# A change to a kernel

A Trainium2 kernel in Tile. Each change is traced through the code before it is run; then its result is given, and at the end why.

## The inputs

From the reference program:

~~~python
D_MODEL = 1024
BATCH = 1
SEQ = 1024
DEPTH = 1
DEC_BATCH = 8
DEC_SEQ = 4
PAST_LEN = 8192
PAGE_SIZE = 128
D_MIX = 2 * D_MODEL
POOL_WIDTH = D_MIX // 4
POOL_WINDOWS = (2, 4, 8, 16)
POOL_GROUPS = len(POOL_WINDOWS)
POOL_GDIM = POOL_WIDTH // POOL_GROUPS
POOL_BUF = max(POOL_WINDOWS) - 1
SSD_WIDTH = D_MIX // 2
SSD_HEAD_DIM = 64
SSD_HEADS = SSD_WIDTH // SSD_HEAD_DIM
SSD_GROUPS = 2
SSD_HPG = SSD_HEADS // SSD_GROUPS
SSD_STATE = 128
SSD_CHUNK = 128
SSD_GN = SSD_GROUPS * SSD_STATE
SSD_CONV_DIM = SSD_WIDTH + 2 * SSD_GN
CONV_WIDTH = 4
LRU_WIDTH = D_MIX // 4
LRU_HEADS = 8
LRU_HDIM = LRU_WIDTH // LRU_HEADS
LRU_C = 8.0
N_MEM = 256
MEM_HEADS = 4
MEM_HDIM = D_MODEL // MEM_HEADS
D_FF = -(-8 * D_MODEL // (3 * 256)) * 256
EPS = 1e-6
OFF_POOL = 0
OFF_Z = OFF_POOL + POOL_WIDTH
OFF_XBC = OFF_Z + SSD_WIDTH
OFF_DT = OFF_XBC + SSD_CONV_DIM
OFF_GATE = OFF_DT + SSD_HEADS
OFF_LRU = OFF_GATE + LRU_WIDTH
N_IN = OFF_LRU + LRU_WIDTH
F32 = jnp.float32
~~~

The reference program's inputs, by name, type and shape:

~~~text
x_prompt: float32 [1, 1024, 1024]
x_sample: float32 [8, 4, 1024]
mem_prompt: float32 [1, 256, 1024]
state_pool: float32 [1, 8, 15, 512]
state_ssd_conv: float32 [1, 8, 3, 1536]
state_ssd: float32 [1, 8, 16, 64, 128]
state_lru_conv: float32 [1, 8, 3, 512]
state_lru: float32 [1, 8, 512]
cache_mem_k: float32 [1, 8, 256, 4, 256]
cache_mem_v: float32 [1, 8, 256, 4, 256]
norm_mix: float32 [1, 1024]
w_in: float32 [1, 1024, 4112]
pool_w: float32 [1, 4, 128, 128]
pool_scale: float32 [1, 512]
ssd_conv_w: float32 [1, 4, 1536]
ssd_conv_b: float32 [1, 1536]
ssd_dt_bias: float32 [1, 16]
ssd_a_log: float32 [1, 16]
ssd_d: float32 [1, 16]
ssd_norm: float32 [1, 1024]
lru_conv_w: float32 [1, 4, 512]
lru_conv_b: float32 [1, 512]
lru_wa: float32 [1, 8, 64, 64]
lru_ba: float32 [1, 8, 64]
lru_wx: float32 [1, 8, 64, 64]
lru_bx: float32 [1, 8, 64]
lru_lambda: float32 [1, 512]
w_out: float32 [1, 2048, 1024]
norm_mem: float32 [1, 1024]
w_mem_q: float32 [1, 1024, 1024]
w_mem_k: float32 [1, 1024, 1024]
w_mem_v: float32 [1, 1024, 1024]
w_mem_o: float32 [1, 1024, 1024]
norm_ffn: float32 [1, 1024]
w_ffn_gate: float32 [1, 1024, 2816]
w_ffn_up: float32 [1, 1024, 2816]
w_ffn_down: float32 [1, 2816, 1024]
norm_final: float32 [1024]
~~~

## The kernel

This version passes the check below. Parts that the changes do not touch are left out, as marked.

~~~python
import heapq
import itertools
from contextlib import ExitStack
import concourse.bass as bass
import concourse.tile as tile
from concourse import mybir
from concourse._compat import with_exitstack
F32 = mybir.dt.float32
F32R = mybir.dt.float32r
AF = mybir.ActivationFunctionType
OP = mybir.AluOpType
PSUM = bass.MemoryType.PSUM
P = 128
SEQ, NB, NS = 1024, 8, 4
ST = NB * NS
T = SEQ + ST
CW = 352
NCH = 3
LASTP = SEQ - 2 * CW
DM = 1024
KD = DM // P
FF = 2816
FT = FF // P
NG, GK = 3, 3
F0 = NG * GK * 2
NB8 = ("B11", "B12", "B21", "B22", "T1", "T2", "T3", "T4")
LAST = ((0, 384), (384, 768), (768, T))
POOL_WINDOWS = (2, 4, 8, 16)
EPS = 1e-6
NCK = SEQ // P
CY = 15 + CW
TH = T // 2
HB = TH // 2
def _offsets():
    widths = dict(conv=16 * 5, pscale=4, gmix=8, gmem=8, gffn=8, gfin=8, gssd=8, dskip=8, alog=16, dtb=16,
                  lba=4, lbx=4, lam=4, lh0=32, sconv=288, lconv=96, icnt=64)
    out, at = {}, 0
    for k, w in widths.items():
        out[k] = (at, at + w)
        at += w
    return out, at
COFF, NCONST = _offsets()
MOFF = dict(tri=(0, 128), ident=(128, 256), tris=(256, 352), blk=(352, 448), bsel=(448, 456))
NMASK = 456
# ... lines 45 to 48 left out
NSMALL = _at
@with_exitstack
def hybrid_step(ctx, tc, xT, memT, consts_d, masks_d, wbd_d, poolw_d, spool_d, w_kv, w_xbc, w_dt, w_lg, w_pool, w_z, h0_d,
# ... lines 52 to 54 left out
    ctx.enter_context(tc.manual_schedule(engines={mybir.EngineType.PE, mybir.EngineType.SP}))
    cp = ctx.enter_context(tc.tile_pool(name="cp", bufs=1))
    wp = ctx.enter_context(tc.tile_pool(name="wp", bufs=2))
    sl = ctx.enter_context(tc.tile_pool(name="sl", bufs=28))
    ps_ = ExitStack()
    ps = ps_.enter_context(tc.tile_pool(name="ps", bufs=4, space=PSUM))
    dr = ctx.enter_context(tc.tile_pool(name="dr", bufs=1, space=bass.MemoryType.DRAM))
    cnt = [0]
    sm_bufs = 5
    def nm(s):
        cnt[0] += 1
        return f"{s}{cnt[0]}"
    def slot(dt=F32, name="s"):
        return sl.tile([P, T], dt, tag="slot", name=nm(name))
    now, queue = [0], []
    def spawn(gen):
        step(gen)
    def step(gen):
        n = next(gen, None)
        if n is not None:
            heapq.heappush(queue, (now[0] + n, next(order), gen))
    def tick():
        now[0] += 1
        while queue and queue[0][0] <= now[0]:
            step(heapq.heappop(queue)[2])
    def drain():
        while queue:
            tick()
    order = itertools.count()
    def mmps():
        return ps.tile([P, CW], F32, tag="mm", name=nm("mm"), bufs=3)
    def smps(shape=(P, 512), name="sm"):
        return ps.tile(list(shape), F32, tag="sm", name=nm(name), bufs=sm_bufs)
    def load_split(src, n, second):
        hi = wp.tile([P, n], F32R, tag="whi", name=nm("whi"), bufs=2, padded_shape=[P, 1024])
        lo = wp.tile([P, n], F32R, tag="wlo", name=nm("wlo"), bufs=2, padded_shape=[P, 1024])
        split_into(src, n, hi, lo, second)
        return hi, lo
    def split_into(src, n, hi, lo, second=nc.vector):
        for a in range(0, n, 512):
            b = min(a + 512, n)
            raw = wp.tile([P, b - a], F32, tag="wraw", name=nm("wraw"), bufs=3, padded_shape=[P, 512])
            nc.sync.dma_start(raw, src[:, a:b])
            nc.scalar.activation(hi[:, a:b], raw, AF.Copy)
            (second if a else nc.vector).tensor_tensor(lo[:, a:b], raw, hi[:, a:b].bitcast(F32), op=OP.subtract)
    def strips():
        lists = [(w_xbc[m], DM) for m in (8, 10, 0, 1, 2, 3, 9, 11, 4, 5, 6, 7)]
        lists += [(w_pool[g], DM) for g in range(4)]
        lists += [(w_lg[4 * j + t], DM) for t in range(4) for j in range(2)]
        lists += [(w_z[m], DM) for m in range(8)]
        mixers = len(lists)
        lists += [(w_out2[m], DM) for m in range(8)] + [(w_out1[m], DM) for m in range(8)]
        lists += [(w_q[m], DM) for m in range(8)]
        lists += [(w_o[0, m], 512) for m in range(8)]
        yield from one_ahead(lists, mixers)
    def one_ahead(lists, mixers=0):
        ahead = None
        for i, (s, n) in enumerate(lists):
            w, ahead = ahead, load_split(s, n, nc.gpsimd if i < mixers else nc.vector)
            if w is not None:
                yield w
        yield ahead
    weights = strips()
    def unit(out, w, xs, cols, kk):
        whi, wlo = w
        for k in range(kk):
            a, b = k * P, k * P + P
            xh, xl = xs[k]
            nc.tensor.matmul(out, whi[:, a:b], xh[:, cols], start=k == 0, stop=False)
            nc.tensor.matmul(out, whi[:, a:b], xl[:, cols], start=False, stop=False)
            nc.tensor.matmul(out, wlo[:, a:b], xh[:, cols], start=False, stop=k == kk - 1)
            if k == kk // 2 - 1:
                tick()
        tick()
    def ch(c):
        return slice(c * CW, (c + 1) * CW)
    cst = cp.tile([P, NCONST], F32, name="cst")
    msk = cp.tile([P, NMASK], F32, name="msk")
    ones = cp.tile([P, P], F32, name="ones")
    nc.vector.memset(ones, 1.0)
    def cc(name, i=None, n=1):
        a, b = COFF[name]
        return cst[:, a:b] if i is None else cst[:, a + i:a + i + n]
    def mk(name):
        a, b = MOFF[name]
        return msk[:, a:b]
# ... lines 141 to 143 left out
    sp = ctx.enter_context(tc.tile_pool(name="sp", bufs=2))
    def newton(r, v, q):
        nc.scalar.activation(q, v, AF.Sqrt)
        nc.vector.reciprocal(r, q)
        nc.vector.tensor_tensor(q, r, r, op=OP.mult)
        nc.vector.tensor_tensor(q, q, v, op=OP.mult)
        nc.vector.tensor_scalar(q, q, -0.5, 1.5, op0=OP.mult, op1=OP.add)
        nc.vector.tensor_tensor(r, r, q, op=OP.mult)
    ready = [True] * NCH
    def rstd(c, acc, rbc, n0=0, n1=2):
# ... lines 154 to 159 left out
        v = sp.tile([P, 3], F32, tag="nv", name=nm("nv"))
        r = sp.tile([P, 3], F32, tag="nr", name=nm("nr"))
        q = sp.tile([P, 3], F32, tag="nq", name=nm("nq"))
# ... lines 163 to 172 left out
    def scaled(c, fn):
        while not ready[c]:
            yield 1
        fn()
    def square_into(acc, src, first, tmp, eng=nc.gpsimd):
        if first:
            nc.scalar.activation(acc, src, AF.Square)
        else:
            nc.scalar.activation(tmp, src, AF.Square)
            eng.tensor_tensor(acc, acc, tmp, op=OP.add)
    def upair(hi, lo, src, gname, m, cols):
        nc.scalar.activation(hi[:, cols], src, AF.Copy, scale=cc(gname, m))
        nc.vector.scalar_tensor_tensor(lo[:, cols], src, cc(gname, m), hi[:, cols].bitcast(F32), op0=OP.mult, op1=OP.subtract)
    ya_dram = dr.tile([P, 8, T], F32, name="ya_dram")
    acs_dram = dr.tile([P, P], F32, name="acs_dram")
    h_dram = dr.tile([P, 8, T], F32, name="h_dram")
    hid_dram = dr.tile([P, FT // 2, 8, TH], F32, name="hid_dram")
    mx_ = ExitStack()
    tp = mx_.enter_context(tc.tile_pool(name="tp", bufs=2))
    sd = mx_.enter_context(tc.tile_pool(name="sd", bufs=1))
    outs = sd.tile([P, NSMALL], F32, name="outs")
    def so(name):
        a, b = SOFF[name]
        return outs[:, a:b]
    def token_rstd(acc, r, v, q):
        pv = smps(name="pv")
        for t in range(9):
            n = min(P, T - t * P)
            nc.tensor.matmul(pv[:n, t:t + 1], acc[:, t * P:t * P + n], ones[:, :1], start=True, stop=True)
        nc.gpsimd.memset(v, 1.0)
        nc.vector.tensor_scalar(v[:, :8], pv[:, :8], 1.0 / DM, EPS, op0=OP.mult, op1=OP.add)
        nc.vector.tensor_scalar(v[:ST, 8:], pv[:ST, 8:9], 1.0 / DM, EPS, op0=OP.mult, op1=OP.add)
        newton(r, v, q)
    kv_order = ExitStack()
    kv_order.enter_context(tc.manual_schedule(engines={mybir.EngineType.Activation, mybir.EngineType.DVE}))
# ... lines 208 to 210 left out
    raws = [slot(name="kvw")[:, :DM] for _ in range(6)]
    kvw = {}
    def issue(i, a=0, b=DM):
        nc.sync.dma_start(raws[i % 6][:, a:b], w_kv[i][:, a:b])
    def split(i, part=(0, DM)):
        if part[0] == 0:
            kvw[i] = slot(F32R, "kvh")[:, :DM], slot(F32R, "kvl")[:, :DM]
        b = slice(*part)
        hi, lo = (t[:, b] for t in kvw[i])
        nc.scalar.activation(hi, raws[i % 6][:, b], AF.Copy)
        nc.vector.tensor_tensor(lo, raws[i % 6][:, b], hi.bitcast(F32), op=OP.subtract)
    mem3 = memT.rearrange("(k p) m -> p k m", p=P)
    def load_mem(j, a, b):
        nc.sync.dma_start(mr[j][:, a:b], mem3[:, 4 * j + a:4 * j + b, :])
    def split_mem(j, a, b):
        for k in range(a, b, 2):
            e = min(k + 2, b)
            nc.scalar.activation(mhi[j][:, k:e], mr[j][:, k:e], AF.Copy)
            nc.vector.tensor_tensor(mlo[j][:, k:e], mr[j][:, k:e], mhi[j][:, k:e].bitcast(F32), op=OP.subtract)
# ... lines 230 to 250 left out
    def rstd_all():
        yield 0
        t9 = tp.tile([P, 27], F32, tag="cy", name="t9", bufs=5, padded_shape=[P, CY])
# ... lines 254 to 263 left out
    def norm_x(c):
        if c == 0:
            u.extend((slot(F32R, "uh"), slot(F32R, "ul")) for _ in range(KD))
        for k in range(KD):
            x, (hi, lo) = xs[k][:, ch(c)], u[k]
            nc.vector.scalar_tensor_tensor(x, x, cc("gmix", k), rb0[:, ch(c)], op0=OP.mult, op1=OP.mult)
            nc.scalar.activation(hi[:, ch(c)], x, AF.Copy)
            (nc.gpsimd if k % 2 else nc.vector).tensor_tensor(lo[:, ch(c)], x, hi[:, ch(c)].bitcast(F32), op=OP.subtract)
    def beside(i):
        if 0 <= i - 1 < KD:
            x = slot(name="x")
            nc.sync.dma_start(x, xT[(i - 1) * P:(i - 1 + 1) * P, :])
            xs.append(x)
        if i + 5 < 16:
            issue(i + 5)
        if i + 1 < 16:
            split(i + 1)
        k = i - 1 - 2
        if 0 <= k < KD:
            square_into(acc, xs[k], k == 0, slot(name="sq") if k else None, nc.vector if k > 4 else nc.gpsimd)
        if k == KD - 1 + 2:
            spawn(rstd_all())
    for m in range(8):
        beside(m)
        pk = ps.tile([P, 256], F32, tag="mm", name=nm("pk"), bufs=3)
        unit(pk, kvw[m], mpairs, slice(0, 256), KD)
        kt = tp.tile([P, 256], F32, tag="cy", name=nm("kt"), bufs=5, padded_shape=[P, CY])
        nc.scalar.activation(kt, pk, AF.Copy)
        nc.scalar.dma_start(ktT[m * P:(m + 1) * P, :], kt)
    wdt = tp.tile([P, KD * 16], F32, tag="cy", name="wdt", bufs=5, padded_shape=[P, CY])
# ... lines 294 to 297 left out
    pv = [ps.tile([P, 512], F32, tag="mm", name=nm("pvv"), bufs=3) for _ in range(3)] + [smps(name="pvv")]
# ... lines 299 to 304 left out
        whi, wlo = kvw[8 + k]
# ... lines 306 to 318 left out
    for i in range(2):
        for j in range(2):
            vn = sd.tile([P, 512], F32, tag="seg", name=nm("vn"), bufs=4)
# ... lines 322 to 328 left out
    def softplus(p, x, n):
        tt = lambda tag: tp.tile([P, n], F32, tag=tag, name=nm("sp"), bufs=1, padded_shape=[P, CY])
# ... lines 331 to 345 left out
    dA = sd.tile([P, 144], F32, name="dA")
    acs = sd.tile([P, 144], F32, name="acs")
    dst = sd.tile([P, 144], F32, name="dst")
    eacs = sd.tile([P, 144], F32, name="eacs")
    cd = sd.tile([P, 256], F32, name="cd")
    dt = sd.tile([P, 144], F32, name="dt")
    m4 = sd.tile([P, 4], F32, name="m4")
    hb = sd.tile([P, 8], F32, name="hb")
    def dt_unit(c):
        p = mmps()
        for k in range(KD):
            for j in range(2):
                nc.tensor.matmul(p, dpad3[:, k, :], u[k][j][:, ch(c)], start=k + j == 0, stop=k + j == KD)
        nc.scalar.activation(dtT[:48, ch(c)], p[:48], AF.Copy)
        if c == NCH - 1:
            spawn(time_steps())
    def time_steps():
        dts = tp.tile([48, 96], F32, tag="cy", name="dts", bufs=5, padded_shape=[P, CY])
# ... lines 364 to 369 left out
        dtx = tp.tile([P, 144], F32, tag="cy", name="dtx", bufs=5, padded_shape=[P, CY])
# ... lines 371 to 377 left out
        aneg = sd.tile([P, 16], F32, name="aneg")
# ... lines 379 to 382 left out
        dAb = tp.tile([ST, NB, 16], F32, tag="cy", name="dAb", bufs=5, padded_shape=[P, 23, 16])
# ... lines 384 to 386 left out
        spl = sd.tile([P, 4], F32, name="spl")
# ... lines 388 to 411 left out
        at = tp.tile([P, P], F32, tag="cy", name="acsT", bufs=5, padded_shape=[P, CY])
# ... lines 413 to 417 left out
    def conv_unit(c, psum, conv_i, sstate, pout, sout, prev, y):
        raw = tp.tile([P, 3 + CW], F32, tag="raw", name=nm("raw"), bufs=3)
# ... lines 420 to 429 left out
        if c == 2:
            rs = tp.tile([P, NB, 7], F32, tag="rs", name=nm("rs"), bufs=2)
# ... lines 432 to 439 left out
    def xbc_proj(tiles):
        for m in tiles:
# ... lines 442 to 444 left out
            for c in range(NCH):
# ... lines 446 to 449 left out
                y = tp.tile([P, CW], F32, tag="cy", name=nm("cy"), bufs=5, padded_shape=[P, CY])
# ... lines 451 to 456 left out
    def ssd_prompt(g):
        Bt, Ct = xbc[8 + g], xbc[10 + g]
        hs = sd.tile([P, 512], F32, tag=f"h{g}", name=nm("h"), bufs=1)
# ... lines 460 to 462 left out
        def load(c):
            segs = [sd.tile([P, 4, P], F32, tag="seg", name=nm("seg"), bufs=4) for _ in range(2)]
            for q in range(2):
                nc.sync.dma_start(segs[q], acs_dram[None, h0(c) + 4 * q:h0(c) + 4 * q + 4, :].to_broadcast([P, 4, P]))
            return segs
        def first(c, segs):
            ea = sd.tile([P, 4, P], F32, tag="ea", name=nm("ea"), bufs=1)
# ... lines 470 to 480 left out
            cbm = sd.tile([P, P], F32, tag="cbm", name=nm("cbm"), bufs=1)
            nc.vector.tensor_tensor(cbm, pcb[:, :P], tri, op=OP.mult)
            btok = sd.tile([P, P], F32, tag="btok", name=nm("btok"), bufs=1)
# ... lines 484 to 487 left out
            xdt = sd.tile([P, 512], F32, tag="xdt", name=nm("xdt"), bufs=2)
            nc.vector.tensor_tensor(r8(xdt), r8(px), bc8(dt, c), op=OP.mult)
            xdd = sd.tile([P, 512], F32, tag="xdd", name=nm("xdd"), bufs=1)
# ... lines 491 to 494 left out
        def second(c, segs, ea, xdt, xdd, btok):
            yt = sd.tile([P, 4, P], F32, tag="yt", name=nm("yt"), bufs=1)
# ... lines 497 to 528 left out
    def ssd_sample(g):
# ... lines 530 to 532 left out
        cs = sd.tile([P, ST], F32, tag="cs", name=nm("cs"), bufs=1)
        nc.scalar.activation(cs, Ct[:, tk], AF.Copy)
        rep3 = lambda t: t[:, None, tk].to_broadcast([P, 3, ST])
        ex = sd.tile([ST, 8, 64], F32, tag="hx", name=nm("ex"), bufs=1, padded_shape=[P, 8, 64])
        nc.vector.tensor_copy(ex, eacs[:ST, hsl][:, :, None].to_broadcast([ST, 8, 64]))
        r3 = [tp.tile([P, 96], F32, tag="r3", name=nm("r3"), bufs=5) for _ in range(5)]
# ... lines 539 to 546 left out
        ebc = sd.tile([P, 4, ST], F32, tag="ebc", name=nm("ebc"), bufs=1)
# ... lines 548 to 551 left out
        cbm = sd.tile([ST, ST], F32, tag="cbms", name=nm("cbms"), bufs=1)
        nc.vector.tensor_tensor(cbm, pcb[:ST, :ST], tris[:, :ST], op=OP.mult)
        b3 = sd.tile([96, P], F32R, tag="b3", name=nm("b3"), bufs=1)
# ... lines 555 to 560 left out
        xdt = sd.tile([96, 512], F32, tag=f"h{g}", name=nm("xdts"), bufs=1, padded_shape=[P, 512])
        nc.vector.tensor_tensor(r8(xdt), r8(px[:96]), bcs(dt), op=OP.mult)
        xdd = sd.tile([96, 512], F32, tag="hx", name=nm("xdds"), bufs=1, padded_shape=[P, 512])
        nc.vector.tensor_tensor(r8(xdd), r8(xdt), bcs(dst), op=OP.mult)
        x3 = sd.tile([96, 512], F32R, tag="x3", name=nm("x3"), bufs=1)
# ... lines 566 to 572 left out
        seg = sd.tile([ST, 8, ST], F32, tag="segs", name=nm("segs"), bufs=1)
# ... lines 574 to 579 left out
        ysm = sd.tile([P, 4, ST], F32, tag="ysm", name=nm("ysm"), bufs=1)
# ... lines 581 to 585 left out
        yof = sd.tile([P, 4, ST], F32, tag="yof", name=nm("yof"), bufs=1)
        tags = [f"h{g}", "hx"] + ["xdd", "yt", "ea"] * g
        ahead = len(tags) // 2
        h0s = []
        def load_state(b):
            h0s.append(sd.tile([P, 512], F32, tag=tags[b % len(tags)], name=nm("h0"), bufs=1))
            nc.sync.dma_start(h0s[-1], h0_d[b, :, g * 512:(g + 1) * 512])
        for b in range(ahead):
            load_state(b)
        for b in range(NB):
# ... lines 596 to 598 left out
            bm = sd.tile([96, P], F32R, tag="bm", name=nm("bm"), bufs=1)
# ... lines 600 to 617 left out
    def ssd():
        yield from ssd_prompt(0)
        spawn(ssd_sample(0))
        yield from ssd_prompt(1)
        yield from ssd_sample(1)
    def lru_unit(t, c, p, raw, wbd, a, s, xgs):
        xc = tp.tile([P, CW], F32, tag="cy", name=nm("xc"), bufs=5, padded_shape=[P, CY])
# ... lines 625 to 631 left out
        lt = lambda n: tp.tile([P, CW], F32, tag="l" + n, name=nm("l" + n), bufs=1, padded_shape=[P, CY])
# ... lines 633 to 640 left out
        xg = tp.tile([P, CW], F32, tag="px", name=nm("xg"), bufs=3, padded_shape=[P, CY])
# ... lines 642 to 652 left out
        tv = tp.tile([P, NB], F32, tag="tv", name=nm("tv"), bufs=2)
# ... lines 654 to 659 left out
    def gate_unit(t, c, p, s):
        gt = tp.tile([P, CW], F32, tag="cy", name=nm("gt"), bufs=5, padded_shape=[P, CY])
        nc.scalar.activation(gt, p, AF.Gelu_apprx_tanh)
        yield 4
        nc.vector.tensor_tensor(gt, s[:, ch(c)], gt, op=OP.mult)
        nc.scalar.dma_start(ya_dram[:, 4 + t, ch(c)], gt)
    def lru():
        for t in range(4):
            wbd = sd.tile([P, 2, P], F32, tag="wbd", name=nm("wbd"), bufs=2)
# ... lines 669 to 681 left out
    H = 15
    def pool_unit(g, win, c, p, raws, pw):
        n = CW if c < 2 else LASTP
        raw = tp.tile([P, H + CW], F32, tag="px", name=nm("praw"), bufs=3)
# ... lines 686 to 691 left out
        if c == 2:
            rs = tp.tile([P, NB, H + NS], F32, tag="prs", name=nm("prs"), bufs=1)
# ... lines 694 to 697 left out
        pl = tp.tile([P, CW], F32, tag="cy", name=nm("pl"), bufs=5, padded_shape=[P, CY])
        s, L, d, i, lo = raw, H + n, 1, 0, 0
        while d < win:
            o = tp.tile([P, H + CW], F32, tag=("li", "lh")[i], name=nm("pws"), bufs=1)
# ... lines 702 to 705 left out
        if c == 0:
            e = tp.tile([P, 16], F32, tag="pe", name=nm("pe"), bufs=1)
            nc.vector.tensor_tensor(e, s[:, H:H + 16], cc("icnt", g * 16, 16), op=OP.mult)
            nc.vector.tensor_tensor(pl[:, :16], e, raw[:, H:H + 16], op=OP.subtract)
        if c == 2:
            s, d, i, lo = rs, 1, 0, 0
            while d < win:
                o = tp.tile([P, NB, H + NS], F32, tag=f"psb{i}", name=nm("psb"), bufs=1)
# ... lines 714 to 720 left out
        ya = tp.tile([P, CW], F32, tag="lr", name=nm("ya"), bufs=1, padded_shape=[P, CY])
        nc.scalar.activation(ya, pp, AF.Copy, scale=cc("pscale", g))
        nc.scalar.dma_start(ya_dram[:, g, ch(c)], ya)
    def pool():
        for g, win in enumerate(POOL_WINDOWS):
            pw = sd.tile([P, P], F32, tag="wbd", name=nm("pw"), bufs=2, padded_shape=[P, 2 * P])
            nc.sync.dma_start(pw, poolw_d[:, g])
            w = next(weights)
            raws = []
            for c in range(NCH):
                p = mmps()
                unit(p, w, u, ch(c), KD)
                spawn(pool_unit(g, win, c, p, raws, pw))
    z_pairs = []
    z_acc = []
    def z_proj(ms):
        for m in ms:
            if m == 0:
                z_acc.extend(sd.tile([P, CW], F32, tag="seg", name=nm("zacc"), bufs=4, padded_shape=[P, 512]) for _ in range(NCH))
# ... lines 740 to 742 left out
            for c in range(NCH):
                p = mmps()
                unit(p, w, u, ch(c), KD)
                zt = tp.tile([P, CW], F32, tag="cy", name=nm("zt"), bufs=5, padded_shape=[P, CY])
# ... lines 747 to 749 left out
                sq = tp.tile([P, CW], F32, tag="cy", name=nm("sq"), bufs=5, padded_shape=[P, CY]) if m else None
# ... lines 751 to 768 left out
    rp = ctx.enter_context(tc.tile_pool(name="rp", bufs=1))
    rbc = rp.tile([P, T], F32, tag="rbc", name="rbc_ssd")
    bp_ = ExitStack()
    bp = bp_.enter_context(tc.tile_pool(name="bp", bufs=1))
    h = [bp.tile([P, T], F32, tag="h", name=nm("h"), bufs=8) for _ in range(8)]
# ... lines 774 to 777 left out
    def reload():
        for i in range(8):
            t = bp.tile([P, T], F32, tag="yr", name=nm("yr"), bufs=2)
            nc.sync.dma_start(t, ya_dram[:, i, :])
            hi, lo = slot(F32R, "yh"), slot(F32R, "yl")
            nc.scalar.activation(hi, t, AF.Copy)
            nc.vector.tensor_tensor(lo, t, hi.bitcast(F32), op=OP.subtract)
            ypairs.append((hi, lo))
            yield 5
    spawn(reload())
    for m in range(8):
# ... lines 789 to 791 left out
        for c in range(NCH):
            p = mmps()
            unit(p, w, z_pairs, ch(c), 8)
            def evac(m=m, c=c, p=p):
                t = bp.tile([P, CW], F32, tag="ev", name=nm("ev"), bufs=3)
                nc.vector.tensor_tensor(t, p, rbc[:, ch(c)], op=OP.mult)
                nc.gpsimd.tensor_tensor(h[m][:, ch(c)], h[m][:, ch(c)], t, op=OP.add)
# ... lines 799 to 801 left out
    def residual(m, c, p, acc, first, gname, tmp, last=True):
        hc = h[m][:, ch(c)]
        nc.vector.tensor_tensor(hc, hc, p, op=OP.add)
        if last:
            square_into(acc, hc, first, tmp)
            if gname:
                upair(*u[m], hc, gname, m, ch(c))
    acc = rp.tile([P, T], F32, tag="acc", name="acc_mem", bufs=1)
    for m in range(8):
        w = next(weights)
        for c in range(NCH):
            p = mmps()
            unit(p, w, ypairs, ch(c), 8)
            tmp = bp.tile([P, CW], F32, tag="ev", name=nm("ev"), bufs=3)
# ... lines 816 to 818 left out
    s2 = ctx.enter_context(tc.tile_pool(name="s2", bufs=1))
    slot2 = lambda dt, name: s2.tile([P, T], dt, tag="slot2", name=nm(name), bufs=5)
    with ExitStack() as at:
        ap = at.enter_context(tc.tile_pool(name="ap", bufs=1))
        o = [None] * 8
        qq = [None] * 8
        rt = ap.tile([P, 9], F32, name="rt")
        nrt = ap.tile([P, 9], F32, name="nrt")
        def score_scale():
            yield 4
            token_rstd(acc, rt, *(ap.tile([P, 9], F32, name=t) for t in ("tv", "tq")))
            nc.vector.tensor_scalar(rt, rt, 1.0 / 16, None, op0=OP.mult)
            nc.vector.tensor_scalar(nrt, rt, -1.0, None, op0=OP.mult)
        def softmax(src, rows, out, t):
            mx = sp.tile([P, 1], F32, tag="mx", name=nm("mx"), bufs=4)
            sm = sp.tile([P, 1], F32, tag="smx", name=nm("smx"), bufs=4)
            nc.vector.tensor_reduce(mx[:rows], src, axis=mybir.AxisListType.X, op=OP.max)
            nc.vector.tensor_tensor(mx[:rows], mx[:rows], nrt[:rows, t:t + 1], op=OP.mult)
            nc.scalar.activation(out, src, AF.Exp, scale=rt[:rows, t:t + 1], bias=mx[:rows], accum_out=sm[:rows])
            nc.vector.reciprocal(sm[:rows], sm[:rows])
            nc.vector.tensor_scalar(out, out, sm[:rows], None, op0=OP.mult)
        def halves(hi, lo, src, eng=nc.vector):
            nc.scalar.activation(hi, src, AF.Copy)
            eng.tensor_tensor(lo, src, hi.bitcast(F32), op=OP.subtract)
        def q_proj(ms):
            for m in ms:
                qq[m] = (slot(F32R, "qh"), slot(F32R, "ql"))
                w = next(weights)
                for c in range(NCH):
                    p = mmps()
                    unit(p, w, u, ch(c), KD)
                    halves(qq[m][0][:, ch(c)], qq[m][1][:, ch(c)], p)
        def raw_tile(src):
            t = ap.tile([P, 2, 256], F32, tag="kvraw", name=nm("kvraw"), bufs=3)
            nc.sync.dma_start(t, src)
            return t
        def cache_pairs():
            ahead = []
            for hd in range(4):
                for src in (kc_d, vc_d):
                    for b in range(NB):
                        hi = ap.tile([P, 2, 256], F32R, tag="kvhi", name=nm("kvhi"), bufs=3)
                        lo = ap.tile([P, 2, 256], F32R, tag="kvlo", name=nm("kvlo"), bufs=3)
                        halves(hi, lo, raw_tile(src[hd, b]), nc.gpsimd if b % 2 else nc.vector)
                        ahead.append((hi, lo))
                        if len(ahead) > 2:
                            yield ahead.pop(0)
            yield from ahead
        def memory_pair(src):
            t = slot2(F32R, "mem")[:, :DM].rearrange("p (s k m) -> p s k m", s=2, k=2)
            halves(t[:, 0], t[:, 1], raw_tile(src))
            return t
        diag = rp.tile([P, T], F32R, tag="rbc", name="diag")
        nc.gpsimd.memset(diag.bitcast(F32), 0.0)
        twice = ap.tile([2 * ST, ST], F32, name="twice")
# ... lines 874 to 876 left out
        def cached(name, side):
# ... lines 878 to 890 left out
            out = ap.tile([2 * ST, 256], F32, tag="cout", name=nm("cout"), bufs=1)
            nc.scalar.activation(out, pr, AF.Copy)
            return out
        def sample_head(hd):
            def queries(k, hi, lo):
                for part, src in ((hi, qq[2 * hd + k][0]), (lo, qq[2 * hd + k][1])):
                    nc.scalar.activation(part, smp(src[:, SEQ:]).bitcast(F32), AF.Copy)
# ... lines 898 to 901 left out
            pr = ap.tile([P, 256], F32, tag="prob", name=nm("probs"), bufs=4)
# ... lines 903 to 915 left out
        def load_keys():
            a = len(kps) * 256
            kps.append(memory_pair(ktT[a:a + 256, :].rearrange("(k p) m -> p k m", p=P)))
        def head(hd):
# ... lines 920 to 926 left out
            for lt in range(13):
                if lt < 8:
# ... lines 929 to 933 left out
                    prs[lt] = ap.tile([P, 256], F32, tag="prob", name=nm("prob"), bufs=4)
                    softmax(pss, P, prs[lt], lt)
                if 2 <= lt < 10:
                    i = lt - 2
                    if i % 2 == 0:
                        pts[i // 2] = ap.tile([P, 2, 2, 256], F32R, tag="pt", name=nm("pt"), bufs=2)
# ... lines 940 to 957 left out
        def opairs(g):
            r = []
            for m in range(4 * g, 4 * g + 4):
                hi, lo = slot(F32R, "oh"), slot2(F32R, "ol") if m == 4 else slot(F32R, "ol")
                for c in range(NCH):
                    nc.scalar.activation(hi[:, ch(c)], o[m][:, ch(c)], AF.Copy)
                    nc.vector.tensor_tensor(lo[:, ch(c)], o[m][:, ch(c)], hi[:, ch(c)].bitcast(F32), op=OP.subtract)
                r.append((hi, lo))
            return r
        spawn(score_scale())
        pairs = cache_pairs()
# ... lines 969 to 978 left out
        def w_o_first(op):
            for m in range(8):
                w = next(weights)
                if m < 7:
                    nc.sync.dma_start(h[m + 1], h_dram[:, m + 1, :])
                for c in range(NCH):
                    p = mmps()
                    unit(p, w, op, ch(c), 4)
                    residual(m, c, p, None, False, None, None, last=False)
# ... lines 988 to 990 left out
        rbc = rp.tile([P, T], F32, tag="rbc", name="rbc_ffn")
    fp_ = ExitStack()
    fp = fp_.enter_context(tc.tile_pool(name="fp", bufs=1, reuse_waits="tile"))
    def both(t, c):
        return t.rearrange("p (s t) -> p s t", s=2)[:, :, c * HB:(c + 1) * HB]
    def rstd2(c):
        pv = smps(name="pv")
        cuts = [(2 * s + i, s * TH + c * HB + i * P, P) for s in range(2) for i in range(2)]
        cuts += [(4 + s, s * TH + c * HB + 2 * P, HB - 2 * P) for s in range(2)]
        for i, a, n in cuts:
            nc.tensor.matmul(pv[:n, i:i + 1], acc[:, a:a + n], ones[:, :1], start=True, stop=True)
        v, r, q = (sp.tile([P, 6], F32, tag=t, name=nm(t)) for t in ("nv", "nr", "nq"))
        nc.gpsimd.memset(v, 1.0)
        nc.vector.tensor_scalar(v[:, :4], pv[:, :4], 1.0 / DM, EPS, op0=OP.mult, op1=OP.add)
        nc.vector.tensor_scalar(v[:HB - 2 * P, 4:], pv[:HB - 2 * P, 4:6], 1.0 / DM, EPS, op0=OP.mult, op1=OP.add)
        newton(r, v, q)
        yield 2
        for s in range(2):
            pb = smps(name="pb")
            a0 = s * TH + c * HB
            for i, a, n in cuts:
                if a0 <= a < a0 + HB:
                    nc.tensor.transpose(pb[:, a - a0:a - a0 + n], r[:n, i:i + 1].to_broadcast([n, P]), ident[:n, :n])
            nc.scalar.activation(rbc[:, a0:a0 + HB], pb[:, :HB], AF.Copy)
    X, UN, T4 = {}, {}, {}
    def pair(hi, lo, src):
        nc.scalar.activation(hi, src, AF.Copy)
        nc.vector.tensor_tensor(lo, src, hi.bitcast(F32), op=OP.subtract)
    def four(t):
        return t.rearrange("p (s t) -> p s t", s=4)
    def normed(c, n0, n1):
        yield n0
        yield from rstd2(c)
        for k in range(4):
            UN[k, c] = u4 = four(slot(name="un"))
            for j in range(2):
                nc.scalar.activation(u4[:, 2 * j:2 * j + 2], both(h[k + 4 * j], c), AF.Copy, scale=cc("gffn", k + 4 * j))
                (nc.gpsimd if j else nc.vector).tensor_tensor(u4[:, 2 * j:2 * j + 2], u4[:, 2 * j:2 * j + 2], both(rbc, c),
                                                              op=OP.mult)
            for j in range(2):
                x = four(slot(F32R, "x"))
                pair(x[:, :2], x[:, 2:], u4[:, 2 * j:2 * j + 2])
                for i in range(2):
                    X[f"B{j + 1}{i + 1}", k, c] = x[:, i], x[:, 2 + i]
            if n1 and k < 3:
                yield n1
    def sums(c, n1):
        T4[c] = four(slot2(F32, "t4"))
        for k in range(4):
            u4 = UN.pop((k, c))
            tt = fp.tile([P, 4, HB], F32, tag="as", name=nm("tt"), bufs=2)
            nc.vector.tensor_tensor(tt[:, 0:2], u4[:, 1::2], u4[:, 0:2], op=OP.subtract)
            nc.vector.tensor_tensor(tt[:, 2], u4[:, 3], tt[:, 0], op=OP.subtract)
            nc.vector.tensor_tensor(T4[c][:, k], u4[:, 2], tt[:, 2], op=OP.subtract)
            x = four(slot(F32R, "x"))
            pair(x[:, :2], x[:, 2:], tt[:, 0:2])
            X["T1", k, c], X["T3", k, c] = (x[:, 0], x[:, 2]), (x[:, 1], x[:, 3])
            if k % 2 == 0:
                second = four(slot(F32R, "x"))
            hi, lo = X["T2", k, c] = second[:, k % 2 * 2], second[:, k % 2 * 2 + 1]
            pair(hi, lo, tt[:, 2])
            yield n1
    def last_sums():
        for c in range(2):
            for k in range(4):
                X["T4", k, c] = X.pop(("B12", k, c))
                pair(*X["T4", k, c], T4[c][:, k])
    held = []
    def hold():
        m = len(held)
        if m % 2 == 0:
            hold.at = [(wp if m < 4 else fp).tile([P, DM], F32R, tag=t if m < 4 else "b" + t, name=nm(t), bufs=2) for t in ("whi", "wlo")]
        hi, lo = (t[:, m % 2 * 512:m % 2 * 512 + 512] for t in hold.at)
        split_into(w_o[1, m], 512, hi, lo)
        held.append((hi, lo))
    def lefts(pairs):
        raws = []
        def load(i):
            r = [fp.tile([P, DM], F32, tag="ar", name=nm("ar"), bufs=4, padded_shape=[P, T]) for _ in range(2)]
            n = pairs[i][2]
            for k in range(2):
                for t, src in zip(r, pairs[i]):
                    nc.sync.dma_start(t[:, k * n:k * n + n], src[:, k * n:k * n + n])
            raws.append(r)
        load(0)
        for i, (_, _, z) in enumerate(pairs):
            (a11, a12), (a21, a22) = [(t[:, :z], t[:, z:2 * z]) for t in raws.pop(0)]
            if i + 1 < len(pairs):
                load(i + 1)
            if i < 2:
                for srcs in ((a11, a12), (a21, a22)):
                    yield [split_left(srcs, z)]
                continue
            sa, sb = (fp.tile([P, DM], F32, tag="as", name=nm("as"), bufs=2, padded_shape=[P, T]) for _ in range(2))
            s1, s2, s3, s4 = sa[:, :z], sa[:, z:2 * z], sb[:, :z], sb[:, z:2 * z]
            nc.gpsimd.tensor_tensor(s1, a21, a22, op=OP.add)
            nc.gpsimd.tensor_tensor(s3, a11, a21, op=OP.subtract)
            nc.vector.tensor_tensor(s2, s1, a11, op=OP.subtract)
            nc.vector.tensor_tensor(s4, a12, s2, op=OP.subtract)
            for srcs in ((a11, s2), (a12, s3), (s1, a22), (s4,)):
                hi, lo = split_left(srcs, z)
                yield [(hi[:, a:a + z], lo[:, a:a + z]) for a in range(0, len(srcs) * z, z)]
    tiles = itertools.count()
    def split_left(srcs, z):
        pool, b = (fp, "b") if next(tiles) % 2 else (wp, "")
        hi, lo = (pool.tile([P, DM], F32R, tag=b + t, name=nm(t), bufs=2) for t in ("whi", "wlo"))
        for j, src in enumerate(srcs):
            a = slice(j * z, j * z + z)
            nc.scalar.activation(hi[:, a], src, AF.Copy)
            nc.vector.tensor_tensor(lo[:, a], src, hi[:, a].bitcast(F32), op=OP.subtract)
        return hi, lo
    batches = []
    def fetch():
        x = next(gen, None)
        if x is not None:
            batches.append(x)
        return x
    def block():
        while len(batches) <= 2 and fetch():
            pass
        w = batches[0].pop(0)
        if not batches[0]:
            batches.pop(0)
        return w
    PRODUCTS = ("B11", 0, True), ("T2", 1, True), ("B21", 0, False), ("T3", 1, False), ("T1", 2, True), ("T4", 3, True), ("B22", 2, False)
    NF2 = FT // 2
    GW = 2 * GK * P
# ... lines 1118 to 1120 left out
    hold()
    for c in range(2):
        for m in range(8):
            while len(held) < min(m + 2, 8):
                hold()
            for s in range(2):
                cols = slice(s * TH + c * HB, s * TH + (c + 1) * HB)
                p = mmps()[:, :HB]
                unit(p, held[m], op1, cols, 4)
                nc.vector.tensor_tensor(h[m][:, cols], h[m][:, cols], p, op=OP.add)
            if m:
                sq = fp.tile([P, 2, HB], F32, tag="sq2", name=nm("sq"), bufs=2)
                nc.scalar.activation(sq, both(h[m], c), AF.Square)
                nc.gpsimd.tensor_tensor(both(acc, c), both(acc, c), sq, op=OP.add)
            else:
                nc.scalar.activation(both(acc, c), both(h[m], c), AF.Square)
            if c and m % 2:
                fetch()
            if c:
                nc.scalar.dma_start(h_dram[:, m, :], h[m])
        if c == 0:
            spawn(normed(0, 4, 6))
    drain()
    ps_.close()
    sm_bufs = 2
    ps_ = ExitStack()
    ps = ps_.enter_context(tc.tile_pool(name="ps2", bufs=2, space=PSUM, reuse_waits="tile"))
    DOWN = ("B11", 0, True), ("T2", 1, True), ("B21", 0, False), ("T3", 2, True), ("T1", 3, True), ("T4", 2, False), ("B22", 3, False)
    def product(i, w, G, c, kk, k0=0, table=PRODUCTS):
        xb, g, begins = table[i]
        whi, wlo = w
        for k in range(kk):
            a, b = k * P, k * P + P
            xh, xl = X[xb, k0 + k, c]
            out = G[g][:, c, :HB]
            nc.tensor.matmul(out, whi[:, a:b], xh, start=begins and k == 0, stop=False, skip_group_check=True)
            nc.tensor.matmul(out, whi[:, a:b], xl, start=False, stop=False, skip_group_check=True)
            nc.tensor.matmul(out, wlo[:, a:b], xh, start=False, stop=k == kk - 1, skip_group_check=True)
        tick()
    def strassen(kk, after, by_part=False, k0=0, table=PRODUCTS):
        G = {}
        if by_part:
            ws = [block() for _ in range(7)]
            for c in range(2):
                for i in range(7):
                    g = PRODUCTS[i][1]
                    if g not in G:
                        G[g] = ps.tile([P, 2, 512], F32, tag="st", name=nm("st"), bufs=3)
                    product(i, ws[i], G, c, kk)
                    after(i, slice(c, c + 1), G)
                G = {}
            return
        for i in range(7):
            g = table[i][1]
            if g not in G:
                G[g] = ps.tile([P, 2, 512], F32, tag="st", name=nm("st"), bufs=3)
            w = block()
            for c in range(2):
                product(i, w, G, c, kk, k0, table)
            after(i, slice(0, 2), G)
    def temps():
        t = slot2(F32, "tm")
        return [t[:, i * TH:(i + 1) * TH].rearrange("p (c t) -> p c t", c=2) for i in range(2)]
    rights = iter([(f"{PRODUCTS[i][0]}", g * GK + k) for g in range(NG) for i in range(7) for k in range(GK)])
    hids = []
    def load_right(wait):
        b, f = next(rights)
        t = slot(F32R, "xd")
        hi, lo = t[:, :TH], t[:, TH:]
        nc.sync.dma_start(lo.bitcast(F32), hid_dram[:, f, NB8.index(b)])
        hids.append(t)
        def split():
            yield wait
            nc.scalar.activation(hi, lo.bitcast(F32), AF.Copy)
            nc.vector.tensor_tensor(lo, lo.bitcast(F32), hi.bitcast(F32), op=OP.subtract)
            for c in range(2):
                X[b, 4 + f, c] = hi[:, c * HB:(c + 1) * HB], lo[:, c * HB:(c + 1) * HB]
        spawn(split())
    def load_h(m):
        h[m] = slot(name="h") if m < 3 else slot2(F32, "h")
        nc.sync.dma_start(h[m], h_dram[:, m, :])
    hid, ws = [], []
    def load_hidden():
        f = F0 + len(hid)
        hi, lo = slot(F32R, "hh"), slot(F32R, "hl")
        nc.sync.dma_start(lo.bitcast(F32), hid_dram[:, f // 2, f % 2 * 2:f % 2 * 2 + 2].rearrange("p s t -> p (s t)"))
        hid.append((hi, lo))
        yield 6
        nc.scalar.activation(hi, lo.bitcast(F32), AF.Copy)
        nc.vector.tensor_tensor(lo, lo.bitcast(F32), hi.bitcast(F32), op=OP.subtract)
    def last_strip():
        t = slot(F32R, "wd")
        m, nf = len(ws), FT - F0
        ws.append((t[:, :nf * P], t[:, nf * P:2 * nf * P]))
        raw = wp.tile([P, nf * P], F32, tag="wraw", name=nm("wraw"), bufs=3)
        nc.sync.dma_start(raw, w_down[m, :, F0 * P:])
        yield 4
        hi, lo = ws[m]
        nc.scalar.activation(hi, raw, AF.Copy)
        nc.vector.tensor_tensor(lo, raw, hi.bitcast(F32), op=OP.subtract)
    tail = [load_hidden] * 4 + [last_strip] * 8
    room = [0]
    def feed(n, wait=6):
        room[0] += n
        while len(hids) < 7 * NG * GK and room[0] >= 1:
            load_right(wait if wait else 3 + len(hids) * 3 // 4)
            room[0] -= 1
        while len(hids) == 7 * NG * GK and tail and room[0] >= (2 if tail[0] is load_hidden else 1):
            room[0] -= 2 if tail[0] is load_hidden else 1
            spawn(tail.pop(0)())
    add, sub, mul = OP.add, OP.subtract, OP.mult
    def keep(f, ga, v):
        s11, s12, s21, s22 = ga
# ... lines 1234 to 1238 left out
        else:
            parts = enumerate(ga)
        yield 2
        for n, t in parts:
            if n == 4 and f < NG * GK:
                yield 6
            nc.sync.dma_start(hid_dram[:, f, n], t.rearrange("p c t -> p (c t)"))
    def beside():
        yield from normed(1, 2, 1)
        yield 1
        yield from sums(0, 2)
        yield from sums(1, 2)
    spawn(beside())
    g2 = [slot2(F32, "tm") for _ in range(2)]
    w4 = [batches.pop(0)[0] for _ in range(4)]
    for c in range(2):
        for n in range(4):
            whi, wlo = w4[n]
            st = ps.tile([P, 2, 512], F32, tag="st", name=nm("st"), bufs=3)
            for t in range(2):
                out = st[:, t, :HB]
                for i in range(8):
                    a, b = i * P, i * P + P
# ... lines 1262 to 1277 left out
    for f in range(1, NF2):
# ... lines 1279 to 1305 left out
        def up(i, cs, G):
# ... lines 1307 to 1326 left out
            if f == NF2 - 1 and cs.start == 0 and i == 6:
                feed(12, 0)
                load_h(0)
                load_h(1)
            elif f == NF2 - 1 and cs.start == 1:
                feed({0: 2, 4: 4, 5: 3}.get(i, 0), 8)
        strassen(4, up, f == NF2 - 1)
        spawn(keep(f, ga, (v22, v12, v21, v11)))
    W = []
    for g in range(NG):
        for m in range(4):
            if g == 0 and m < 3:
                for i in (2 * m + 2, 2 * m + 3):
                    load_h(i)
            if (g, m) == (0, 0):
                feed(2)
            if g == 0:
                if m % 2 == 0:
# ... lines 1345 to 1348 left out
            def down(i, cs, G):
                at = G[DOWN[i][1]][:, cs, :HB]
                if (g, i) == (0, 0):
                    nc.scalar.activation(W[m], at, AF.Copy)
                else:
                    to = (W[m], W[m], h11, h22, h22, h21, h12)[i]
                    nc.vector.tensor_tensor(to, to, at, op=add)
                if g == NG - 1 and i == 1:
                    for x in (h22, h21, h12):
                        nc.gpsimd.tensor_tensor(x, x, W[m], op=add)
                if m == 3:
                    feed(3)
            strassen(GK, down, k0=4 + g * GK, table=DOWN)
    while tail:
        spawn(tail.pop(0)())
    drain()
    ps_.close()
    sm_bufs = 5
    ps_ = ExitStack()
    ps = ps_.enter_context(tc.tile_pool(name="ps3", bufs=4, space=PSUM, reuse_waits="tile"))
    if True:
        def finish(a, b, sq, n0, n1):
            yield n0
            n = b - a
            pv = smps(name="pv")
            v, r, q = (fp.tile([P, 4], F32, tag=t, name=nm(t), bufs=2) for t in ("fv", "fr", "fq"))
# ... lines 1375 to 1393 left out
        for a, b in LAST:
            for m in range(8):
                p = ps.tile([P, b - a], F32, tag="mm", name=nm("mm"), bufs=3)
# ... lines 1397 to 1399 left out
                sq = fp.tile([P, b - a], F32, tag="ar", name=nm("sq"), bufs=4, padded_shape=[P, T])
# ... lines 1401 to 1411 left out
_OUTS = dict(yT=(DM, T), ktT=(DM, 256), vN=(256, DM), smallo=(P, NSMALL), pssd=(P, DM), sssd=(NB, P, DM))
def _layout(i):
    import numpy as np
    c = np.ascontiguousarray
    def strips(w, kk=None):
        k, m = w.shape
        return c(w.reshape(k // P, P, m // P, P).transpose(2, 1, 0, 3).reshape(m // P, P, k))
    def feat(v):
        f = v.shape[-1]
        v = v.reshape(-1, f // P, P)
        return c(v.transpose(2, 1, 0)).reshape(P, -1)
    def rows(v):
        return np.broadcast_to(v.reshape(1, -1), (P, v.size))
# ... lines 1425 to 1444 left out
    m[:ST, 256:352] = np.tile((ss <= ls) & (ss // NS == ls // NS), 3)
    m[:ST, 352:448] = np.tile(ss // NS == ls // NS, 3)
# ... lines 1447 to 1473 left out
    at = [2 * GK * g + 2 * k + j for g in range(NG) for j in range(2) for k in range(GK)] + list(range(F0, FT))
# ... lines 1475 to 1481 left out
    def back(name, *lead):
        a, b = SOFF[name]
        n = int(np.prod(lead))
        return c(s[:, a:b].reshape(P, -1, n).transpose(2, 1, 0).reshape(1, *lead, -1))
# ... lines 1486 to 1491 left out
def kernel(**inputs):
    import numpy as np
    import concourse.bacc as bacc
    from concourse.bass_utils import run_bass_kernel_spmd
    arrays = _layout({k: np.asarray(v) for k, v in inputs.items()})
    nc = bacc.Bacc("TRN2", target_bir_lowering=False, num_devices=1, dynamic_dma_scratch_size=1024)
    args = {k: nc.dram_tensor(k, a.shape, mybir.dt.from_np(a.dtype), kind="ExternalInput").ap() for k, a in arrays.items()}
    args |= {k: nc.dram_tensor(k, s, F32, kind="ExternalOutput").ap() for k, s in _OUTS.items()}
    with tile.TileContext(nc) as tc:
        hybrid_step(tc, **args)
    r = run_bass_kernel_spmd(nc, [arrays], core_ids=[0])
    return _unlayout(r.results[0])
~~~

## The check

Each version is built for the chip and then run in the instruction-level simulator with its race detector on. The run must end, and the outputs must be finite and agree with the reference within bounds. A version can fail by a data race, a semaphore race, a deadlock, NaN or inf, wrong values, a read of memory that it has not written, or a refusal by the build. The simulator fills memory that was never written with NaN and refuses most reads of bytes that still belong to an earlier tile. Tile gives a tile its slot at its first write; tiles of one tag take their slots in the order in which the code first writes them, while other ready work may be reordered; a deadlock over slots is found when the kernel is built.

## Change 1, to the kernel above

~~~diff
--- before.py
+++ after.py
@@ -993,7 +993,7 @@
     fp = fp_.enter_context(tc.tile_pool(name="fp", bufs=1, reuse_waits="tile"))
     def both(t, c):
         return t.rearrange("p (s t) -> p s t", s=2)[:, :, c * HB:(c + 1) * HB]
-    def rstd2(c):
+    def rstd2(c, n):
         pv = smps(name="pv")
         cuts = [(2 * s + i, s * TH + c * HB + i * P, P) for s in range(2) for i in range(2)]
         cuts += [(4 + s, s * TH + c * HB + 2 * P, HB - 2 * P) for s in range(2)]
@@ -1004,7 +1004,7 @@
         nc.vector.tensor_scalar(v[:, :4], pv[:, :4], 1.0 / DM, EPS, op0=OP.mult, op1=OP.add)
         nc.vector.tensor_scalar(v[:HB - 2 * P, 4:], pv[:HB - 2 * P, 4:6], 1.0 / DM, EPS, op0=OP.mult, op1=OP.add)
         newton(r, v, q)
-        yield 2
+        yield n
         for s in range(2):
             pb = smps(name="pb")
             a0 = s * TH + c * HB
@@ -1018,27 +1018,30 @@
         nc.vector.tensor_tensor(lo, src, hi.bitcast(F32), op=OP.subtract)
     def four(t):
         return t.rearrange("p (s t) -> p s t", s=4)
-    def normed(c, n0, n1):
+    def normed(c, n0, n1, n2):
         yield n0
-        yield from rstd2(c)
-        for k in range(4):
+        yield from rstd2(c, n1)
+        def norm(k):
             UN[k, c] = u4 = four(slot(name="un"))
             for j in range(2):
                 nc.scalar.activation(u4[:, 2 * j:2 * j + 2], both(h[k + 4 * j], c), AF.Copy, scale=cc("gffn", k + 4 * j))
                 (nc.gpsimd if j else nc.vector).tensor_tensor(u4[:, 2 * j:2 * j + 2], u4[:, 2 * j:2 * j + 2], both(rbc, c),
                                                               op=OP.mult)
+        norm(0)
+        for k in range(4):
+            yield n2
+            if k < 3:
+                norm(k + 1)
             for j in range(2):
                 x = four(slot(F32R, "x"))
-                pair(x[:, :2], x[:, 2:], u4[:, 2 * j:2 * j + 2])
+                pair(x[:, :2], x[:, 2:], UN[k, c][:, 2 * j:2 * j + 2])
                 for i in range(2):
                     X[f"B{j + 1}{i + 1}", k, c] = x[:, i], x[:, 2 + i]
-            if n1 and k < 3:
-                yield n1
     def sums(c, n1):
         T4[c] = four(slot2(F32, "t4"))
         for k in range(4):
             u4 = UN.pop((k, c))
-            tt = fp.tile([P, 4, HB], F32, tag="as", name=nm("tt"), bufs=2)
+            tt = four(slot2(F32, "tt"))
             nc.vector.tensor_tensor(tt[:, 0:2], u4[:, 1::2], u4[:, 0:2], op=OP.subtract)
             nc.vector.tensor_tensor(tt[:, 2], u4[:, 3], tt[:, 0], op=OP.subtract)
             nc.vector.tensor_tensor(T4[c][:, k], u4[:, 2], tt[:, 2], op=OP.subtract)
@@ -1072,27 +1075,40 @@
                 for t, src in zip(r, pairs[i]):
                     nc.sync.dma_start(t[:, k * n:k * n + n], src[:, k * n:k * n + n])
             raws.append(r)
+        def cut(i):
+            return [(t[:, :pairs[i][2]], t[:, pairs[i][2]:2 * pairs[i][2]]) for t in raws[i]]
+        def sum_tile():
+            return fp.tile([P, DM], F32, tag="as", name=nm("as"), bufs=2, padded_shape=[P, T])
+        def first_sum(i):
+            z, (_, (a21, a22)) = pairs[i][2], cut(i)
+            sa[i] = sum_tile()
+            nc.gpsimd.tensor_tensor(sa[i][:, :z], a21, a22, op=OP.add)
+        sa = {}
         load(0)
         for i, (_, _, z) in enumerate(pairs):
-            (a11, a12), (a21, a22) = [(t[:, :z], t[:, z:2 * z]) for t in raws.pop(0)]
+            (a11, a12), (a21, a22) = cut(i)
             if i + 1 < len(pairs):
                 load(i + 1)
             if i < 2:
-                for srcs in ((a11, a12), (a21, a22)):
+                for n, srcs in enumerate(((a11, a12), (a21, a22))):
                     yield [split_left(srcs, z)]
                 continue
-            sa, sb = (fp.tile([P, DM], F32, tag="as", name=nm("as"), bufs=2, padded_shape=[P, T]) for _ in range(2))
-            s1, s2, s3, s4 = sa[:, :z], sa[:, z:2 * z], sb[:, :z], sb[:, z:2 * z]
-            nc.gpsimd.tensor_tensor(s1, a21, a22, op=OP.add)
+            if i not in sa:
+                first_sum(i)
+            ta, tb = sa.pop(i), sum_tile()
+            s1, s2, s3, s4 = ta[:, :z], ta[:, z:2 * z], tb[:, :z], tb[:, z:2 * z]
             nc.gpsimd.tensor_tensor(s3, a11, a21, op=OP.subtract)
             nc.vector.tensor_tensor(s2, s1, a11, op=OP.subtract)
-            nc.vector.tensor_tensor(s4, a12, s2, op=OP.subtract)
-            for srcs in ((a11, s2), (a12, s3), (s1, a22), (s4,)):
+            for n, srcs in enumerate(((a11, s2), (a12, s3), (s1, a22), (s4,))):
                 hi, lo = split_left(srcs, z)
+                if n == 1:
+                    nc.vector.tensor_tensor(s4, a12, s2, op=OP.subtract)
+                if n == 2 and i + 1 < len(pairs):
+                    first_sum(i + 1)
                 yield [(hi[:, a:a + z], lo[:, a:a + z]) for a in range(0, len(srcs) * z, z)]
     tiles = itertools.count()
     def split_left(srcs, z):
-        pool, b = (fp, "b") if next(tiles) % 2 else (wp, "")
+        pool, b = (fp, "b") if next(tiles) % 4 > 1 else (wp, "")
         hi, lo = (pool.tile([P, DM], F32R, tag=b + t, name=nm(t), bufs=2) for t in ("whi", "wlo"))
         for j, src in enumerate(srcs):
             a = slice(j * z, j * z + z)
@@ -1118,6 +1134,8 @@
     gen = lefts([(w_gu[j, 2 * f], w_gu[j, 2 * f + 1], 512) for f in range(NF2) for j in range(2)] +
                 [(w_down[2 * m, :, g * GW:(g + 1) * GW], w_down[2 * m + 1, :, g * GW:(g + 1) * GW], GK * P)
                  for g in range(NG) for m in range(4)])
+    order_ = ExitStack()
+    order_.enter_context(tc.manual_schedule(engines={mybir.EngineType.Activation, mybir.EngineType.DVE, mybir.EngineType.Pool}))
     hold()
     for c in range(2):
         for m in range(8):
@@ -1139,7 +1157,7 @@
             if c:
                 nc.scalar.dma_start(h_dram[:, m, :], h[m])
         if c == 0:
-            spawn(normed(0, 4, 6))
+            spawn(normed(0, 5, 5, 4))
     drain()
     ps_.close()
     sm_bufs = 2
@@ -1244,7 +1262,7 @@
                 yield 6
             nc.sync.dma_start(hid_dram[:, f, n], t.rearrange("p c t -> p (c t)"))
     def beside():
-        yield from normed(1, 2, 1)
+        yield from normed(1, 4, 3, 1)
         yield 1
         yield from sums(0, 2)
         yield from sums(1, 2)
@@ -1325,9 +1343,10 @@
                 vec(u2, u2, at(2), op=add)
                 vec(s12[:, cs], s12[:, cs], u2, op=mul)
             if f == NF2 - 1 and cs.start == 0 and i == 6:
-                feed(12, 0)
+                feed(7, 0)
                 load_h(0)
                 load_h(1)
+                feed(5, 0)
             elif f == NF2 - 1 and cs.start == 1:
                 feed({0: 2, 4: 4, 5: 3}.get(i, 0), 8)
         strassen(4, up, f == NF2 - 1)
@@ -1362,6 +1381,7 @@
     while tail:
         spawn(tail.pop(0)())
     drain()
+    order_.close()
     ps_.close()
     sm_bufs = 5
     ps_ = ExitStack()
~~~

### Trace

1. Hunks in order.
 - `rstd2(c, n)`: a yield count replaces the constant 2.
 - `normed`: split into `norm(k)`, run one k ahead of the `pair` calls; new yields. Tags "un" and "x" (both in "slot", 28 bufs).
 - `sums`: `tt` moves from fp tag "as" to s2 tag "slot2" (5 bufs).
 - `lefts`: `raws` is indexed instead of popped; `first_sum(i + 1)` is issued after split n == 2; `s4` is issued after split n == 1. Tags "as" (2) and "ar" (4).
 - `split_left`: the pool pattern becomes wp, wp, fp, fp.
 - `order_`: `manual_schedule` on Activation, DVE and Pool, from before the first `hold()` to after the `drain()` that follows the down phase.
 - `normed` arguments become (0,5,5,4) and (1,4,3,1).
 - `feed(12, 0)` becomes 7, two `load_h`, then 5.

2. Consequence of `order_`. PE and SP are already manual at the top of the kernel. Inside the new region ACT, DVE and Pool also keep the traced order. A first write on ACT that needs a slot therefore holds back every later ACT instruction until that slot is free. The question for every tag: does any tile need a slot whose last reader cannot run until something later on the same queue has run?

3. "as" tag. For pair i, `ta` holds s1,s2 and `tb` holds s3,s4. Split n=0 reads s2, n=1 reads s3, then `s4` reads s2, and n=2 reads s1, the last use of `ta`. Only then does `first_sum(i + 1)` write a third tile, into `ta`'s slot. The next `tb` follows split n=3, the last read of s4. Two slots suffice. `first_sum(i + 1)` reads `raws[i + 1]`, filled by the `load(i + 1)` at the head of the same iteration. The columns `:z` and `z:2*z` match what `load` writes.

4. "ar" tag. `load(i + 1)` needs the two tiles of pair i-1, whose readers (up to `s4` and split n=2) were all traced by the end of iteration i-1. Keeping Python references in `raws` adds no access. Closed.

5. "slot2". After the hold loop op1's extra low half is dead. T4[0], T4[1] and two `g2` tiles make 4, plus one `tt`, 5 of 5. `tt` for k+1 is first written on DVE after the `pair` calls of k, which are its last readers. No cycle in the printed lines.

6. "slot". `normed(0)` takes 4 un + 8 x = 12, `normed(1)` brings 24. Each trip of `sums` frees one un before adding one or two tiles, giving 26 after c=0 and 28 after c=1, the limit exactly. Running `norm` one k ahead leaves the total the same.

7. X entries at trace time. `normed(1, 4, 3, 1)` sets its last X at tick 4+3+4 = 11; formerly it was tick 7. Whether the c=1 half of the f=0 phase comes after tick 11 depends on ticks in omitted lines 1262-1277. Left open.

8. Weight tiles in the hold loop. `hold` gives wp to m=0..3 (two tiles) and fp to m=4..7 (two). `fetch()` runs at c=1, m=1,3,5,7, and produces split tiles 0..3. Tile 0 goes to wp after held 0,1 finished; tile 1 to wp after held 2,3; tile 2 to fp after held 4,5; tile 3 to fp after held 6,7. The new pattern `% 4 > 1` fits in-order queues here.

9. Weight tiles in ordinary `strassen`. Four slots exist: wp "whi"/"wlo" 2, fp "bwhi"/"bwlo" 2, and tile n reuses the slot of tile n-4. `block()` fetches while `len(batches) <= 2`, and the previous product has already been traced by then, so its own fetch leaves at most 3 tiles outstanding. Fits.

10. Weight tiles in `strassen(4, up, f == NF2 - 1)` with `by_part` true, which holds for f=10. Here `ws = [block() for _ in range(7)]` runs before any product. Each pair yields batches of 2,2,2,1 products; call them A,B,C,D, and E,F the next pair's first two. At the end of the previous seven blocks `batches` is [A,B].
 - block 1: length 2, fetch C, take from A.
 - block 2: length 3, take from A; A leaves the list: [B,C].
 - block 3: fetch D, take from B.
 - block 4: take from B: [C,D].
 - block 5: length 2, fetch E.
 - block 7: length 2 again, fetch F.
 Is the generator perhaps empty at E? No: `gen` goes on with 12 `w_down` pairs after the 22 `w_gu` pairs, so E and F are the first `w_down` splits.

11. Slot of E. Tiles 0..3 belong to f=0 and every later pair takes four, so A is 0 mod 4. A and B lie in wp, C and D in fp. E is again wp, and both wp slots hold A and B. E's first write is in `split_left`, `nc.scalar.activation(hi[:, a], src, AF.Copy)`. It needs A released, thus the last matmul that reads A: `product(0/1, ws[i], G, 1, kk)` in the c=1 pass.

12. Can PE reach those products while ACT stands at E? In c=0 the groups are g = 0,1,0,1,2,3,2, four "st" tiles against `bufs=3`. At i=5 the fourth needs an earlier group's bank pair, which must be read out by `up`. Those calls are traced by `after(i, ...)`, later than all seven `block()` calls, hence later than E's copy on ACT and E's `lo` subtract on DVE. The subtract takes `hi` as input, so DVE stands behind ACT. Could Pool evacuate instead? The Trainium skill's PSUM page says GpSimd cannot access PSUM, nor can DMA; only ScalarE and VectorE can read it. Both are blocked.

13. The cycle: E's ACT copy waits for PE's c=1 products on A; PE waits at c=0, i=5 for an "st" slot; that slot waits for an `up` readout queued behind E on ACT or DVE. Even with a fourth slot, c=1 needs fresh "st" tiles. Before the change ACT and DVE were free to run `up` ahead of E; the new `order_` removes that freedom. The body of `up` is partly omitted, but its place after the blocks is printed.

14. `feed(7, 0)`, two `load_h`, `feed(5, 0)`: `room` ends at 0 either way, and 14 "slot" tiles are taken against 14 freed X tiles of c=0. Only DMA order moves. `rstd2(c, n)` has its sole caller updated.

15. Weighing. Step 7 depends on unseen ticks. Steps 10 to 13 follow from printed lines and hold on every schedule the manual order permits: the two look-ahead splits inside the by-part `strassen` ask for slots of weights not yet used. The forecast is a deadlock over slots, found while the kernel is built.

Verdict before the run: it deadlocks (chance of passing: 10 in 100).

### Result

The version deadlocked.

~~~text
DeadlockException: Deadlock detected!
Tile fv2718_19654 (needed by I-19657, InstMemset from kernel.py::1395) is waiting for a slot of tag 'fv' of pool 'fp' (bufs=2); all of that tag's slots are held by fv2679_19316, fv2700_19497.
Tile whi2368_16567 (needed by I-16569, InstActivation from kernel.py::1115) is waiting for a slot of tag 'whi' of pool 'wp' (bufs=2); all of that tag's slots are held by whi2353_16452, whi2356_16511.
Tile xd2378_16682 (needed by I-16683, InstDMACopy from kernel.py::1208) is waiting for a slot of tag 'slot' of pool 'sl' (bufs=28); all of that tag's slots are held by x1929_11527, x1930_11530, x1935_11570, x1936_11573, x1945_11625, x1946_11628, x1950_11663, x1951_11666, x1970_11908, x1971_11911, x1973_11931, x1974_11934, x1976_11954, x1977_11957, x1978_11972, x1979_11975, x1983_11997, x1986_12031, x1995_12083, x1998_12117, x2004_12160, x2005_12163, x2007_12194, x2013_12237, x2014_12240, x2016_12271, xd2376_16678, xd2377_16680.
If the tiles on a line above must be live at the same time, raise bufs= for their tag or give some of them another tag.
  line 1520, in kernel: with tile.TileContext(nc) as tc:
~~~

## Trying a fix

Steps 10 to 13 found this. whi2368 is tile E, and whi2353 and whi2356 are A and B. PE likely stops already at i=2, which accumulates into the group that up(0) reads behind E. The xd2378 and fv2718 waits likely follow. E and F must be fetched after A's and B's c=1 products.

~~~diff
--- before.py
+++ after.py
@@ -1122,6 +1122,6 @@
             batches.append(x)
         return x
-    def block():
-        while len(batches) <= 2 and fetch():
+    def block(ahead=2):
+        while len(batches) <= ahead and fetch():
             pass
         w = batches[0].pop(0)
@@ -1179,5 +1179,5 @@
         G = {}
         if by_part:
-            ws = [block() for _ in range(7)]
+            ws = [block(2 if i < 4 else 0) for i in range(7)]
             for c in range(2):
                 for i in range(7):
@@ -1187,4 +1187,6 @@
                     product(i, ws[i], G, c, kk)
                     after(i, slice(c, c + 1), G)
+                    if c and i in (1, 3):
+                        fetch()
                 G = {}
             return
~~~

The seven blocks now fetch only C and D. E is split after the c=1 product i=1, the last use of A, and F after i=3, the last use of B. The list again holds two batches when the down phase starts, so its later fetches keep their rhythm. The slot counts stay the same. The risk is a second deadlock in the down phase or the left-out lines, where the manual order on three more engines has not yet been tested. Chance of passing: 77 in 100.

The patched version passed the check.

The run confirms that the deadlock is gone and that the down phase builds; the patched version was not run on a chip. The patch cures the fault and only moves the fetches of E and F from before the by-part products into their c=1 pass. "E and F must be fetched after" is stricter than the rule: either may be traced earlier, as long as no readout that A's or B's c=1 products wait for is queued behind it. The stop at i=2 rests on left-out lines of `up`. No run tested the two fetch changes apart.

## Why change 1 failed

Under manual order, a first write that waits for a slot holds back everything traced after it on its queue. The rule follows from the code and the message. Before change 1, ACT and DVE were not ordered in this region, so an `up` readout could run ahead of a look-ahead split whose slot was not yet free.

On a chip. The build stops while the instructions are being ordered, so no program exists and nothing reaches a chip.

The trace in hindsight. Steps 10 to 12 decided it: E asks for A's slot before A's c=1 products, with the readouts queued behind E.

Step 13 is false in "PE waits at c=0, i=5 for an "st" slot": no `st` line is printed, and the four c=0 T1/T3 tiles (`x1983`, `x1986`, `x1995`, `x1998`) are still held, so PE had not finished i=4. Step 12 leaned on the same point; the omitted body of `up` hides the exact one.

Other counts hold: two "as" slots, five "slot2", 24, 26 and 28 "slot" tiles, tick 11. The patched version keeps the ticks that step 7 left open, and it passes.

To carry over. When a change puts the evacuating engines in manual order, check every prefetch traced ahead of a batch of products: its first write must not need a slot whose last reader waits for readouts queued behind that prefetch.
